# A change to a kernel

A Trainium2 kernel in Tile for eight cores. Each change is traced through the code before it is run; then its result is given, and at the end why.

## The inputs

From the reference program:

~~~python
D_MODEL = 2048
BATCH = 1
SEQ = 512
DEPTH = 2
GRID_W = 64
CTX_LEN = 256
EPS = 1e-6
CHUNK = 128
A_WIDTH = D_MODEL // 2
A_GROUPS = 8
A_GROUP_DIM = A_WIDTH // A_GROUPS
B_HEADS = 8
B_QK_DIM = 64
B_V_DIM = 2 * B_QK_DIM
B_QK_WIDTH = B_HEADS * 2 * B_QK_DIM
B_WIDTH = B_HEADS * B_V_DIM
Q_BLOCK = 128
ROPE_BASE = 10000.0
C_WIDTH = D_MODEL
C_CONV_W = 31
C_PAD = (C_CONV_W - 1) // 2
A_U_END = A_WIDTH
A_V_END = A_U_END + A_WIDTH
A_G_END = A_V_END + A_WIDTH
B_Q_END = A_G_END + B_QK_WIDTH
B_K_END = B_Q_END + B_QK_WIDTH
B_V_END = B_K_END + B_WIDTH
EVEN_IN = B_V_END + B_WIDTH
EVEN_MIX = A_WIDTH + B_WIDTH
ODD_IN = 3 * C_WIDTH
N_EVEN = (DEPTH + 1) // 2
N_ODD = DEPTH // 2
kernel_name = "hybrid_gmlp_diffattn_conformer_prefix_dit"
_first_inputs = setup_float32
~~~

The reference program's inputs, by name, type and shape, before any split over the cores:

~~~text
x: bfloat16 [1, 512, 2048]
c: bfloat16 [1, 2048]
ctx: bfloat16 [1, 256, 2048]
c_ctx: bfloat16 [2048]
e_norm_g: bfloat16 [1, 2048]
e_ada_w: bfloat16 [1, 2048, 6144]
e_ada_b: bfloat16 [1, 6144]
e_w_in: bfloat16 [1, 2048, 7168]
e_a_vnorm_g: bfloat16 [1, 1024]
e_a_ws: bfloat16 [1, 8, 128, 128]
e_a_bs: bfloat16 [1, 8, 128]
e_b_qnorm_g: bfloat16 [1, 64]
e_b_knorm_g: bfloat16 [1, 64]
e_b_lambda: bfloat16 [1, 4, 64]
e_b_onorm_g: bfloat16 [1, 128]
e_w_out: bfloat16 [1, 2048, 2048]
o_norm_g: bfloat16 [1, 2048]
o_ada_w: bfloat16 [1, 2048, 6144]
o_ada_b: bfloat16 [1, 6144]
o_w_in: bfloat16 [1, 2048, 6144]
o_dw_w: bfloat16 [1, 31, 2048]
o_dw_b: bfloat16 [1, 2048]
o_ln_g: bfloat16 [1, 2048]
o_ln_b: bfloat16 [1, 2048]
o_w_out: bfloat16 [1, 2048, 2048]
~~~

## The kernel

This version passes the check below. Parts that the changes do not touch are left out, as marked.

~~~python
import numpy as np
from concourse import bass, mybir
AF = mybir.ActivationFunctionType
OP = mybir.AluOpType
AX = mybir.AxisListType
BF, F32, F16, I32 = mybir.dt.bfloat16, mybir.dt.float32, mybir.dt.float16, mybir.dt.int32
ALL = ("core_a", "core_b", "hbm")
ENG = {mybir.EngineType.PE, mybir.EngineType.Activation, mybir.EngineType.DVE, mybir.EngineType.Pool, mybir.EngineType.SP}
P = 128
EPS = 1e-6
LAMBDA_INIT = 0.2
def input_shard_spec():
# ... lines 13 to 26 left out
    inv = 10000.0 ** (-np.arange(0, 32, 2, dtype=np.float32) / 32)
# ... lines 28 to 34 left out
def kernel(tc, ins, outs):
    nc = tc.nc
    out = outs[0]
    V, S, T, G = nc.vector, nc.scalar, nc.tensor, nc.gpsimd
    sync = nc.sync
    with (
        tc.tile_pool(name="cst", bufs=1) as cst,
        tc.tile_pool(name="big", bufs=1) as big,
        tc.tile_pool(name="ex", bufs=1) as ex,
        tc.tile_pool(name="wk", bufs=2) as wk,
        tc.psum_pool(name="ps", bufs=2) as ps,
    ):
        def psB(name):
            return ps.tile([P, 2, 512], F32, name=name, tag="B", bufs=2)
        def psS(name, dt=F32):
            n = 512 if dt == F32 else 1024
            return ps.tile([P, n], dt, name=name, tag="s", bufs=4)
        pid = sync.partition_id()
        own = bass.ds(pid * 256, 256)
# ... lines 54 to 56 left out
        def ada_b(dst, src, r0):
            for s in range(3):
                sync.dma_start(out=dst[r0 + 2 * s:r0 + 2 + 2 * s, :],
                               in_=src[0, bass.ds(pid * 256 + s * 2048, 256)].rearrange("(j c) -> j c", c=P))
# ... lines 61 to 63 left out
        xr = [xrt[:, i] for i in range(6)]
        xv = ins["x"][0].rearrange("(i p) d -> i p d", p=P)
        cv_ = ins["ctx"][0].rearrange("(i p) d -> i p d", p=P)
        ada = big.tile([P, 3, 16, 256], BF, name="ada", tag="ada")
        adav = ins["e_ada_w"][0].rearrange("(t p) (s d) -> s p t d", p=P, s=3)
        ident_d = nc.inline_tensor(np.eye(P, dtype=np.float32), name="ident_c")
        rope_d = nc.inline_tensor(rope_tables(), name="rope_c")
        idf = cst.tile([P, P], F32, name="idf")
        V.memset(se[:], 0.0)
# ... lines 73 to 84 stand in the diff
        w0v = ins["e_w_in"][0].rearrange("(t p) (s c) -> t p s c", p=P, s=7)
        w0s = ins["e_w_in"][0].rearrange("(t p) (s c) -> s p t c", p=P, s=7)
        w0b = big.tile([P, 3, 16, P], BF, name="w0b", tag="w0b")
        sb = cst.tile([P, P], BF, name="sb")
        V.memset(sb[:], 0.0)
        rope = cst.tile([P, 4, 2, 64], F32, name="rope")
        wsr = cst.tile([P, P], BF, name="wsr")
        small = [
# ... lines 93 to 99 left out
            (sb[8:10, :], row2(ins["o_norm_g"])),
            (sb[16:18, :], row2(ins["o_ln_g"])),
            (sb[18:20, :], row2(ins["o_ln_b"])),
            (sb[20:22, :], row2(ins["o_dw_b"])),
            (sb[22:23, :], ins["e_a_vnorm_g"][:, :]),
            (sb[32:94, :], ins["o_dw_w"][0].rearrange("k (j c) -> (k j) c", c=P)),
# ... lines 106 to 125 stand in the diff
        a0g = ex.tile([P, 8, 8], F32, name="a0g")
        st0m = ex.tile([P, 4], F32, name="st0m")
        st0g = ex.tile([P, 8, 4], F32, name="st0g")
        yam = ex.tile([P, 512], BF, name="yam")
        yag = ex.tile([P, 8, 512], BF, name="yag")
        ybm = [ex.tile([P, 256], BF, name=f"ybm{h}") for h in range(2)]
# ... lines 132 to 138 left out
        x1g = [ex.tile([P, 8, 512], BF, name=f"x1g{h}") for h in range(2)]
# ... lines 140 to 147 left out
        with tc.manual_schedule(engines=ENG), tc.collective(replica_groups=[list(range(8))], shared_outs=[d[:] for d in dests], sems=16) as cc:
            free_sems = list(cc.sems)
            def gather(dst, src):
                s = free_sems.pop()
                n = cc.remote_dma_broadcast_einops(dst, src[:], remote_sem=s, repeat="R p f -> S p R f")
                cc.wait_inc(s, n, acquire=[dst])
            def rsqrt(dst, src, shape):
                h = wk.tile(shape, F32, name="rs_h", tag="rs_h")
                ti = wk.tile(shape, I32, name="rs_i", tag="rs_i")
                t = wk.tile(shape, F32, name="rs_t", tag="rs_t")
                V.tensor_scalar(ti[:], src.bitcast(I32), 1, None, op0=OP.logical_shift_right)
                V.tensor_scalar(h[:], src, -0.5, None, op0=OP.mult)
                V.tensor_scalar(ti[:], ti[:], -1.0, 1597463007.0, op0=OP.mult, op1=OP.add)
                y = ti[:].bitcast(F32)
                for _ in range(2):
                    V.tensor_tensor(t[:], y, y, op=OP.mult)
                    V.tensor_tensor(t[:], t[:], h[:], op=OP.mult)
                    V.scalar_tensor_tensor(dst, t[:], 1.5, y, op0=OP.add, op1=OP.mult)
                    y = dst
            idb = cst.tile([P, P], BF, name="idb")
            idh = cst.tile([P, P], F16, name="idh")
            V.tensor_copy(idb[:], idf[:])
            V.tensor_copy(idh[:], idf[:])
            onesb = cst.tile([P, P], BF, name="onesb")
            onesf = cst.tile([P, P], F32, name="onesf")
            G.memset(onesb[:], 1.0)
# ... lines 174 to 193 stand in the diff
            T.transpose(pc[:, 0:32], sac[:], idf[0:32, 0:32])
            ch = cst.tile([P, 16, 4], F16, name="ch")
            pcv = pc[:, 0:32].rearrange("p (c t) -> p t c", c=2)
            V.tensor_copy(ch[:, :, 0:2], pcv)
            V.tensor_tensor(ch[:, :, 2:4], pcv, ch[:, :, 0:2], op=OP.subtract)
            psm = psS("psm", BF)
            T.transpose(psm[:, 0:32], se[:], idb[0:32, 0:32])
            sm = cst.tile([P, P], F32, name="sm")
            V.tensor_copy(sm[:, 0:8], psm[:, 0:8])
            def ada_mv(w, s, dst):
                for j in range(2):
# ... lines 205 to 211 stand in the diff
            m0 = cst.tile([P, 4, 2], F32, name="m0")
            pav = pa[:, 0:16].rearrange("p (m c) -> p m c", c=4)
            m0l = cst.tile([P, 4, 2], F32, name="m0l")
            V.tensor_copy(m0l[:], pav[:, :, 2:4])
            V.tensor_tensor(m0[:], pav[:, :, 0:2], m0l[:], op=OP.add)
            a0mv = a0m[:].rearrange("p (s j c) -> p s j c", s=2, j=2)
            for j in range(2):
                V.tensor_scalar(m0[:, j, :], m0[:, j, :], sm[:, 4 + j:5 + j], 1.0, op0=OP.add, op1=OP.add)
# ... lines 220 to 232 stand in the diff
                    gb = bc[:, g * 64:g * 64 + 64]
                    G.tensor_tensor(cg[:, :, g, :], rope[:, :, 0, :], gb.unsqueeze(1).broadcast_to([P, 4, 64]), op=OP.mult)
                    gv_ = gb.rearrange("p (h r f) -> p h r f", h=2, r=2)
                    so = sg[:, :, g, :].rearrange("p i (h r f) -> p i h r f", h=2, r=2)
                    rs = rope[:, :, 1, :].rearrange("p i (h r f) -> p i h r f", h=2, r=2)
# ... lines 238 to 241 left out
                lamt = cst.tile([P, 2, 64], F32, name="lamt")
# ... lines 243 to 245 left out
            bc = cst.tile([P, 512], F32, name="bc")
            bsb = cst.tile([P, P], F32, name="bsb")
            cg = cst.tile([P, 4, 2, 64], F32, name="cg")
            sg = cst.tile([P, 4, 2, 64], F32, name="sg")
            nlam = cst.tile([P, 1], F32, name="nlam")
            def lam_consts(lamt):
                lam2 = cst.tile([P, 2], F32, name="lam2")
                V.tensor_reduce(lam2[:], lamt[:], axis=AX.X, op=OP.add)
# ... lines 254 to 321 stand in the diff
            def src_qk(i):
                if i < 4:
                    return acc(i)[:, 0:256].rearrange("p (g d) -> p g d", d=64), slice(i * 4, i * 4 + 4)
                j = i - 4
                return cx[:, j * 256:j * 256 + 128].rearrange("p (g d) -> p g d", d=64), slice(16 + 2 * j, 18 + 2 * j)
            def ev_sq(i):
                s, sl = src_qk(i)
                n = s.shape[1]
                sq = wk.tile([P, 4, 64], F32, name="sqk", tag="f1k", bufs=7)
# ... lines 331 to 350 stand in the diff
                tq = wk.tile([P, 640], F16, name="tq", tag="tq", bufs=2)
                tqs[i] = tq
                tv = tq[:, 0:512].rearrange("p (g d) -> p g d", d=128)
                if i < 4:
                    Bm = wk.tile([P, 4, 64], F32, name="Bm", tag="f1k", bufs=7)
                    for g in range(2):
                        qv = qn[i][:, 2 * g:2 * g + 2].rearrange("p m (h r f) -> p m h r f", h=2, r=2)
                        bv = Bm[:, 2 * g:2 * g + 2].rearrange("p m (h r f) -> p m h r f", h=2, r=2)
                        sv = sg[:, i, g].rearrange("p (h r f) -> p h r f", h=2, r=2)
# ... lines 360 to 372 left out
            def rope_pe(i):
                tq = tqs[i]
                pq = psS("pq", F16)
                for g in range(0 if i < 4 else 2, 4):
                    T.transpose(pq[:, g * P:(g + 1) * P], tq[:, g * P:(g + 1) * P], idh[:])
                for m in range(2):
                    T.transpose(pq[0:64, (4 + m) * P:(5 + m) * P], tq[:, 512 + m * 64:576 + m * 64], idh[:])
                cs = slice(i * P, (i + 1) * P)
                if i < 4:
                    S.copy(QT[:, :, cs], pq[:, 0:256].rearrange("p (m c) -> p m c", m=2))
                V.tensor_copy(KT[:, :, cs], pq[:, 256:512].rearrange("p (m c) -> p m c", m=2))
# ... lines 384 to 402 stand in the diff
            QT = att[:, 0:1024].rearrange("p (m c) -> p m c", m=2)
# ... lines 404 to 517 stand in the diff
            def gmlp_norm():
                rv = cst.tile([P, 4], F32, name="rv")
                sv0 = cst.tile([P, 4], F32, name="sv0")
                V.tensor_reduce(sv0[:], st0g[:].rearrange("p r i -> p i r"), axis=AX.X, op=OP.add)
                V.tensor_scalar(sv0[:], sv0[:], 1.0 / 1024, EPS, op0=OP.mult, op1=OP.add)
                rsqrt(rv[:], sv0[:], [P, 4])
                G.tensor_tensor(vn[:], gv[:], rv[:].unsqueeze(2).broadcast_to([P, 4, P]), op=OP.mult)
            def gmlp_mix():
                pmx = psS("pmx")
# ... lines 527 to 542 stand in the diff
                V.tensor_tensor(m1[:], pov[:, :, 0], m1l[:], op=OP.add)
                V.scalar_tensor_tensor(a1[:], m1[:, 2:4], 1.0, sm[:, 8:10], op0=OP.add, op1=OP.mult)
                V.tensor_copy(sh1m[:], m1[:, 0:2])
                gather(sh1g[:], sh1m)
# ... lines 547 to 581 stand in the diff
            xoT = late[:, 0:1024].rearrange("p (j c) -> p j c", j=2)
            def odd_gate():
                for j in range(2):
                    V.tensor_scalar(dgt[:, j * P:(j + 1) * P], idf[:], m1[:, 4 + j:5 + j], None, op0=OP.mult)
                pgt = psS("pgt")
                T.matmul(pgt[:, 0:256], lhsT=onesf[:], rhs=dgt[:], start=True, stop=True)
                V.tensor_copy(gtb[:], pgt[:, 0:256])
            def x_own():
                for j in range(2):
                    px = psS("px", BF)
# ... lines 592 to 604 stand in the diff
            for h in range(2):
                hs = slice(h * 256, (h + 1) * 256)
                for j in range(2):
                    js = slice(j * P, (j + 1) * P)
                    for r in range(8):
                        T.matmul(px1[:, j, hs], lhsT=wo0[:, 8 + r, js], rhs=ybg[h][:, r, :], start=False, stop=(r == 7),
                                 skip_group_check=True)
# ... lines 612 to 633 left out
            for i in range(4):
                pr_ = psS("pr_", BF)
# ... lines 636 to 655 stand in the diff
                        T.matmul(dst[:, h * 256:(h + 1) * 256], lhsT=w1[:, s, t, j * P:(j + 1) * P],
                                 rhs=x1g[h][:, t // 2, (t % 2) * 256:(t % 2 + 1) * 256], start=(t == 0), stop=(t == 15))
            yp = [late[:, 9216:9760], late[:, 9760:10304]]
            for j in range(2):
                G.memset(yp[j][:, 0:15], 0.0)
                G.memset(yp[j][:, 527:542], 0.0)
# ... lines 662 to 747 left out
~~~

## The check

Each version is built for the chip and then run in the instruction-level simulator with its race detector on. The run must end, and the outputs must be finite and agree with the reference within bounds. A version can fail by a data race, a semaphore race, a deadlock, NaN or inf, wrong values, a read of memory that it has not written, or a refusal by the build. The simulator fills memory that was never written with NaN and refuses most reads of bytes that still belong to an earlier tile. Tile gives a tile its slot at its first write; tiles of one tag take their slots in the order in which the code first writes them, while other ready work may be reordered; a deadlock over slots is found when the kernel is built.

## Change 1, to the kernel above

~~~diff
--- before.py
+++ after.py
@@ -73,12 +73,11 @@
         sync.dma_start(out=sa[0:16, :], in_=ins["c"][0].rearrange("(t p) -> t p", p=P))
         sync.dma_start(out=sa[16:32, :], in_=ins["c_ctx"].rearrange("(t p) -> t p", p=P))
         sync.dma_start(out=idf[:], in_=ident_d[:, :])
-        sync.dma_start(out=xr[0], in_=xv[0])
         sync.dma_start(out=ada[:, 1], in_=adav[1][:, :, own])
         sync.dma_start(out=ada[:, 0], in_=adav[0][:, :, own])
         sync.dma_start(out=se[0:2, :], in_=row2(ins["e_norm_g"]))
         ada_b(se, ins["e_ada_b"], 2)
-        for i in range(1, 4):
+        for i in range(4):
             sync.dma_start(out=xr[i], in_=xv[i])
         rb = cst.tile([1, 640], BF, name="rb")
         w0a = big.tile([P, 16, 512], BF, name="w0a", tag="w0a")
@@ -106,20 +105,20 @@
         ]
         for t in range(16):
             sync.dma_start(out=w0a[:, t].rearrange("p (s c) -> p s c", s=4), in_=w0v[t][:, 3:7, hd])
+            if t == 3:
+                for i in range(2):
+                    sync.dma_start(out=xr[4 + i], in_=cv_[i])
             if t >= 4 and small:
                 d, sr = small.pop(0)
                 sync.dma_start(out=d, in_=sr)
-            if t == 8:
-                for i in range(2):
-                    sync.dma_start(out=xr[4 + i], in_=cv_[i])
         for d, sr in small:
             sync.dma_start(out=d, in_=sr)
+        ada_b(sb, ins["o_ada_b"], 10)
+        sync.dma_start(out=ada[:, 2], in_=adav[2][:, :, own])
         for s in (1, 0, 2):
             sync.dma_start(out=w0b[:, s], in_=w0s[s][:, :, hd])
-        ada_b(sb, ins["o_ada_b"], 10)
         xo = big.tile([P, 4, 256], BF, name="xo")
         sync.dma_start(out=xo[:], in_=ins["x"][0].rearrange("(i p) d -> p i d", p=P)[:, :, own])
-        sync.dma_start(out=ada[:, 2], in_=adav[2][:, :, own])
         wo0 = big.tile([P, 16, 256], BF, name="wo0")
         sync.dma_start(out=wo0[:], in_=ins["e_w_out"][0].rearrange("(t p) d -> p t d", p=P))
         a0m = ex.tile([P, 8], F32, name="a0m")
@@ -174,20 +173,19 @@
             G.memset(onesf[:], 1.0)
             ssx = cst.tile([P, 6, 2], F32, name="ssx")
             rx = cst.tile([P, 6], F32, name="rx")
-            dhl = [cst.tile([P, P], F16, name=f"dhl{i}") for i in range(6)]
+            xT = big.tile([P, 16, 768], BF, name="xT", tag="hi")
+            def x_T(i):
+                for h in range(2):
+                    pt = psS("pt", BF)
+                    for k in range(8):
+                        t = 8 * h + k
+                        T.transpose(pt[:, k * P:(k + 1) * P], xr[i][:, t * P:(t + 1) * P], idb[:])
+                    (S.copy if h == 0 else V.tensor_copy)(xT[:, 8 * h:8 * h + 8, i * P:(i + 1) * P],
+                                                          pt[:].rearrange("p (t c) -> p t c", c=P))
             def x_stats(i):
-                j1 = wk.tile([P, 1024], BF, name="junk1", tag="f2k", bufs=4)
-                j2 = wk.tile([P, 1024], BF, name="junk2", tag="f2k", bufs=4)
-                S.activation(j1[:], xr[i][:, 0:1024], AF.Square, accum_out=ssx[:, i, 0:1])
-                V.scalar_tensor_tensor(j2[:], xr[i][:, 1024:2048], 1.0, xr[i][:, 1024:2048], op0=OP.mult, op1=OP.mult,
-                                       accum_out=ssx[:, i, 1:2])
-            def x_diag(i0, n):
-                t = wk.tile([P, n], F32, name="xs_t", tag="xs_t")
-                V.tensor_tensor(t[:], ssx[:, i0:i0 + n, 0], ssx[:, i0:i0 + n, 1], op=OP.add)
-                V.tensor_scalar(t[:], t[:], 1.0 / 2048, EPS, op0=OP.mult, op1=OP.add)
-                rsqrt(rx[:, i0:i0 + n], t[:], [P, n])
-                for i in range(n):
-                    V.tensor_scalar(dhl[i0 + i][:], idh[:], rx[:, i0 + i:i0 + i + 1], None, op0=OP.mult)
+                for h in range(2):
+                    j1 = wk.tile([P, 1024], BF, name="junk1", tag="f2k", bufs=4)
+                    S.activation(j1[:], xr[i][:, h * 1024:(h + 1) * 1024], AF.Square, accum_out=ssx[:, i, h:h + 1])
             sac = cst.tile([32, P], F32, name="sac")
             S.activation(sac[:], sa[:], AF.Silu)
             pc = psS("pc")
@@ -205,7 +203,6 @@
                     for t in range(16):
                         T.matmul(dst[:, j * 4:j * 4 + 4], lhsT=w[:, s, t, j * P:(j + 1) * P], rhs=ch[:, t, :],
                                  start=(t == 0), stop=(t == 15))
-            x_stats(0)
             pa = psS("pa")
             ada_mv(ada, 1, pa[:, 0:8])
             ada_mv(ada, 0, pa[:, 8:16])
@@ -220,13 +217,27 @@
                 V.tensor_scalar(a0mv[:, 0, j, :], m0[:, j, :], sm[:, j:j + 1], None, op0=OP.mult)
                 V.tensor_scalar(a0mv[:, 1, j, :], m0[:, 2 + j, :], sm[:, 2 + j:3 + j], None, op0=OP.add)
             gather(a0g[:], a0m)
+            def bcast_rows(vec, name):
+                d = wk.tile([P, 2, 512], BF, name=name + "_d", tag="f2k", bufs=4)
+                vl = wk.tile([P, 4], F32, name=name + "_l", tag="vl")
+                vh = wk.tile([P, 4], BF, name=name + "_h", tag="vh")
+                V.tensor_copy(vh[:], vec[:, 0:4])
+                for i in range(4):
+                    V.tensor_scalar(d[:, 0, i * P:(i + 1) * P], idb[:], vec[:, i:i + 1], None, op0=OP.mult)
+                V.tensor_tensor(vl[:], vec[:, 0:4], vh[:], op=OP.subtract)
+                for i in range(4):
+                    V.tensor_scalar(d[:, 1, i * P:(i + 1) * P], idb[:], vl[:, i:i + 1], None, op0=OP.mult)
+                p = psS(name)
+                for q in range(2):
+                    T.matmul(p[:], lhsT=onesb[:], rhs=d[:, q, :], start=(q == 0), stop=(q == 1))
+                return p
             def bcast_consts():
                 pb = psS("pb")
                 T.matmul(pb[:], lhsT=onesb[0:1, :], rhs=rb[:, 0:512], start=True, stop=True)
                 pb2 = psS("pb2")
                 T.matmul(pb2[:, 0:P], lhsT=onesb[0:1, :], rhs=rb[:, 512:640], start=True, stop=True)
-                V.tensor_copy(bc[:], pb[:])
-                V.tensor_copy(bsb[:], pb2[:, 0:P])
+                S.copy(bc[:], pb[:])
+                S.copy(bsb[:], pb2[:, 0:P])
                 G.tensor_scalar(bc[:, 0:64], bc[:, 0:64], 0.125, None, op0=OP.mult)
                 G.tensor_scalar(bc[:, 384:512], bc[:, 384:512], 1.0 - LAMBDA_INIT, None, op0=OP.mult)
                 for g in range(2):
@@ -254,68 +265,158 @@
                 S.activation(lam2[:], lam2[:], AF.Exp)
                 V.tensor_tensor(nlam[:], lam2[:, 1:2], lam2[:, 0:1], op=OP.subtract)
                 V.tensor_scalar(nlam[:], nlam[:], -LAMBDA_INIT, None, op0=OP.add)
-            x_stats(1)
-            x_stats(2)
-            x_stats(3)
-            x_diag(0, 4)
-            hi = big.tile([P, 16, 512], F16, name="hi", tag="hi")
-            def make_h(t, rows, n, c):
-                pt = psS("pt")
-                for q, i in enumerate(rows):
-                    T.matmul(pt[:, q * P:(q + 1) * P], lhsT=xr[i][:, t * P:(t + 1) * P], rhs=dhl[i][:], start=True, stop=True)
-                r, j = t // 2, t % 2
-                av, sv = a0g[:, r, j * 2 + c:j * 2 + c + 1], a0g[:, r, 4 + j * 2 + c:5 + j * 2 + c]
-                hit = hi[:, t, :] if c == 0 else wk.tile([P, 256], F16, name="hic", tag="hic", bufs=3)[:]
-                lot = wk.tile([P, 512], F16, name="lot", tag="lot", bufs=3)
-                h32 = wk.tile([P, 512], F32, name="h32", tag="f2k", bufs=4)
-                S.activation(hit, pt[:, 0:n], AF.Identity, scale=av, bias=sv)
-                if c == 1 or t % 2 == 1:
-                    V.tensor_scalar(h32[:, 0:n], pt[:, 0:n], av, sv, op0=OP.mult, op1=OP.add)
-                else:
-                    S.activation(h32[:, 0:n], pt[:, 0:n], AF.Identity, scale=av, bias=sv)
-                V.tensor_tensor(lot[:, 0:n], h32[:, 0:n], hit, op=OP.subtract)
-                return hit, lot
+            x_T(0)
+            x_T(1)
+            x_T(2)
+            wring = x1g[0][:].rearrange("p r f -> p (r f)").bitcast(F16)
+            wcr = x1g[1][:].rearrange("p r f -> p (r f)").bitcast(F16)
+            w0bh = w0b[:].bitcast(F16)
+            inv = cst.tile([P, 6], F32, name="inv")
             qa = [psB("qa0"), psB("qa1")]
+            sh4 = cst.tile([P, 16, 4], F16, name="sh4")
             def acc(i):
                 return qa[i // 2][:, i % 2, :]
-            LAG = 5
-            hl = {}
+            def a_of(t, c):
+                r, j = t // 2, t % 2
+                return a0g[:, r, j * 2 + c:j * 2 + c + 1]
+            def wprime(t):
+                o = (t % 4) * 768
+                wh, wl = wring[:, o:o + 512], wring[:, o + 512:o + 768]
+                V.tensor_scalar(wh, w0a[:, t, :], a_of(t, 0), None, op0=OP.mult)
+                V.scalar_tensor_tensor(wl, w0a[:, t, 0:256], a_of(t, 0), wh[:, 0:256], op0=OP.mult, op1=OP.subtract)
+                return wh, wl
+            def wprime_c(t):
+                o = (t % 4) * 384
+                wh, wl = wcr[:, o:o + 256], wcr[:, o + 256:o + 384]
+                S.activation(wh, w0a[:, t, 128:384], AF.Copy, scale=a_of(t, 1))
+                V.scalar_tensor_tensor(wl, w0a[:, t, 128:256], a_of(t, 1), wh[:, 0:128], op0=OP.mult, op1=OP.subtract)
+                return wh, wl
+            def pass_x(t, rows):
+                wh, wl = wp[t]
+                for i in rows:
+                    T.matmul(acc(i), lhsT=xT[:, t, i * P:(i + 1) * P], rhs=wh, start=(t == 0), stop=False)
+                for i in rows:
+                    T.matmul(acc(i)[:, 0:256], lhsT=xT[:, t, i * P:(i + 1) * P], rhs=wl, start=False, stop=False)
+            def pass_c(u):
+                wh, wl = wpc[u]
+                for i in range(2):
+                    xs = xT[:, u, (4 + i) * P:(5 + i) * P]
+                    o = cx[:, i * 256:(i + 1) * 256]
+                    T.matmul(o, lhsT=xs, rhs=wh, start=(u == 0 and i == 0), stop=False, skip_group_check=True)
+                    T.matmul(o[:, 0:128], lhsT=xs, rhs=wl, start=False, stop=False, skip_group_check=True)
+            def sh_w(t, secs):
+                for q in secs:
+                    w = w0a[:, t, q * P:(q + 1) * P] if q < 4 else w0b[:, q - 4, t, :]
+                    T.matmul(pw7[:, q * 4:q * 4 + 4], lhsT=w, rhs=sh4[:, t, :], start=(t == 0 and q == 0), stop=(t == 15),
+                             skip_group_check=True)
+            shc = cst.tile([P, 7, 2], F32, name="shc")
+            shl = cst.tile([P, 7, 2], F32, name="shl")
+            sh3 = cst.tile([P, 7, 2, 3], F16, name="sh3")
+            shr = cst.tile([3, 9 * P], F16, name="shr")
+            ir = cst.tile([3, 6 * P], F16, name="ir")
+            def split3(dst, col, pat):
+                h, l = pat
+                for x in h:
+                    V.tensor_copy(dst(x), col)
+                V.tensor_tensor(dst(l), col, dst(h[0]), op=OP.subtract)
+            def sh_rows(q0, q1, secs, c0):
+                pq = pw7[:, q0 * 4:q1 * 4].rearrange("p (s m c) -> p s m c", m=2, c=2)
+                V.tensor_copy(shl[:, q0:q1], pq[:, :, 1, :])
+                V.tensor_tensor(shc[:, q0:q1], pq[:, :, 0, :], shl[:, q0:q1], op=OP.add)
+                split3(lambda x: sh3[:, q0:q1, :, x], shc[:, q0:q1], ((0, 2), 1))
+                pr = psS("psr", F16)
+                for n, (q, c) in enumerate(secs):
+                    T.transpose(pr[0:3, n * P:(n + 1) * P], sh3[:, q, c, :], idh[:])
+                S.copy(shr[:, c0:c0 + len(secs) * P], pr[0:3, 0:len(secs) * P])
+            def x_rstd():
+                t = wk.tile([P, 6], F32, name="xs_t", tag="xs_t")
+                V.tensor_tensor(t[:], ssx[:, :, 0], ssx[:, :, 1], op=OP.add)
+                V.tensor_scalar(t[:], t[:], 1.0 / 2048, EPS, op0=OP.mult, op1=OP.add)
+                rsqrt(rx[:], t[:], [P, 6])
+                V.tensor_tensor(inv[:], t[:], rx[:], op=OP.mult)
+                i3 = cst.tile([P, 6, 3], F16, name="i3")
+                split3(lambda x: i3[:, :, x], inv[:], ((0, 1), 2))
+                pr = psS("pir", F16)
+                for i in range(6):
+                    T.transpose(pr[0:3, i * P:(i + 1) * P], i3[:, i, :], idh[:])
+                S.copy(ir[:], pr[0:3, 0:6 * P])
+                for lo, n, g, r0 in ((0, 4, 4, 0), (16, 2, 2, 4)):
+                    v = rexp[:, lo:lo + n * g].rearrange("p (i g) -> p i g", g=g)
+                    V.tensor_copy(v, rx[:, r0:r0 + n].unsqueeze(2).broadcast_to([P, n, g]))
+                V.scalar_tensor_tensor(r2e[:], rexp[:], 1.0 / 64, rexp[:], op0=OP.mult, op1=OP.mult)
+                prx = bcast_rows(rx, "prx")
+                S.copy(rxb[:], prx[:])
+            rexp = cst.tile([P, 20], F32, name="rexp")
+            r2e = cst.tile([P, 20], F32, name="r2e")
+            rxb = wcr[:, 1536:2560].bitcast(F32)
+            LAG = 4
+            wp, wpc = {}, {}
             cx = psS("cx")
-            for t in range(2):
-                hl[t] = make_h(t, (0, 1, 2, 3), 512, 0)
+            pw7 = psS("pw7")
+            wp[0] = wprime(0)
+            wp[1] = wprime(1)
+            sh4v = sh4[:].rearrange("p (r j) c -> p r j c", j=2)
+            shg = a0g[:, :, 4:8].rearrange("p r (j c) -> p r j c", c=2)
+            V.tensor_copy(sh4v[:, :, :, 0:2], shg)
+            V.tensor_tensor(sh4v[:, :, :, 2:4], shg, sh4v[:, :, :, 0:2], op=OP.subtract)
             for t in range(16 + LAG):
                 if t + 2 < 16:
-                    hl[t + 2] = make_h(t + 2, (0, 1, 2, 3), 512, 0)
+                    wp[t + 2] = wprime(t + 2)
                 u = t - LAG
                 if -1 <= u < 15:
-                    hl[16 + u + 1] = make_h(u + 1, (4, 5), 256, 1)
-                if t < 16:
-                    hit, lot = hl[t]
+                    wpc[u + 1] = wprime_c(u + 1)
+                if t == 0:
+                    pass_x(0, (0, 1, 2))
+                    x_T(3)
+                    pass_x(0, (3,))
+                elif t < 16:
+                    pass_x(t, (0, 1, 2, 3))
+                if u >= 0:
+                    pass_c(u)
+                if t == 2:
+                    x_T(4)
+                if t == 3:
+                    x_T(5)
+                if t < 6:
+                    x_stats(t)
+                if t == 6:
+                    x_rstd()
+                if t == 7:
+                    lamt = bcast_consts()
+                if t == 8:
+                    lam_consts(lamt)
+                    pw = psS("pw", BF)
+                    T.transpose(pw[:, 0:P], wsr[:], idb[:])
+                    T.transpose(pw[:, P:2 * P], sb[:], idb[:])
+                    wsT = cst.tile([P, P], BF, name="wsT")
+                    S.copy(wsT[:], pw[:, 0:P])
+                    S.copy(sm[:, 8:P], pw[:, P + 8:2 * P])
+                if 4 <= t < 12:
+                    for q in range(2):
+                        sh_w(2 * (t - 4) + q, range(4))
+                if t == 9:
+                    pg = psS("pg")
+                    ada_mv(ada, 2, pg[:, 0:8])
+                    gt0 = cst.tile([P, 2], F32, name="gt0")
+                    pgv = pg[:, 0:8].rearrange("p (j c) -> p j c", c=4)
+                    gtl = cst.tile([P, 2], F32, name="gtl")
+                    V.tensor_tensor(gtl[:], pgv[:, :, 2], sm[:, 6:8], op=OP.add)
+                    V.tensor_tensor(gt0[:], pgv[:, :, 0], gtl[:], op=OP.add)
+                if t == 13:
+                    sh_rows(0, 4, ((0, 0), (1, 0), (2, 0), (3, 0), (1, 1), (2, 1)), 0)
+                if 12 <= t < 16:
+                    for q in range(4):
+                        tt = 4 * (t - 12) + q
+                        sh_w(tt, (5, 4, 6))
+                        S.activation(w0bh[:, :, tt, :], w0b[:, :, tt, :], AF.Copy, scale=a_of(tt, 0))
+                if t == 15:
                     for i in range(4):
-                        rs = slice(i * P, (i + 1) * P)
-                        T.matmul(acc(i), lhsT=hit[:, rs], rhs=w0a[:, t, :], start=(t == 0), stop=False)
-                    for i in range(4):
-                        rs = slice(i * P, (i + 1) * P)
-                        T.matmul(acc(i)[:, 0:256], lhsT=lot[:, rs], rhs=w0a[:, t, 0:256], start=False, stop=(t == 15))
-                if u >= 0:
-                    hit, lot = hl[16 + u]
-                    for i in range(2):
-                        rs = slice(i * P, (i + 1) * P)
-                        o = cx[:, i * 256:(i + 1) * 256]
-                        T.matmul(o, lhsT=hit[:, rs], rhs=w0a[:, u, 128:384], start=(u == 0 and i == 0), stop=False, skip_group_check=True)
-                        T.matmul(o[:, 0:128], lhsT=lot[:, rs], rhs=w0a[:, u, 128:256], start=False, stop=(u == 15), skip_group_check=True)
-                if t == 0:
-                    x_stats(4)
-                if t == 1:
-                    x_stats(5)
-                if t == 2:
-                    x_diag(4, 2)
-                if t == 8:
-                    lamt = bcast_consts()
-                if t == 12:
-                    lam_consts(lamt)
+                        T.matmul(acc(i), lhsT=ir[:, i * P:(i + 1) * P], rhs=shr[:, 0:512], start=False, stop=True)
+            for i in range(2):
+                T.matmul(cx[:, i * 256:(i + 1) * 256], lhsT=ir[:, (4 + i) * P:(5 + i) * P], rhs=shr[:, 512:768], start=False, stop=True,
+                         skip_group_check=True)
             v16 = cst.tile([P, 6, P], F16, name="v16")
-            gbg = cst.tile([P, 4, P], F32, name="gbg")
+            gbg = wring[:, 3072:4096].bitcast(F32).rearrange("p (i c) -> p i c", i=4)
             ssk = cst.tile([P, 20], F32, name="ssk")
             rk = cst.tile([P, 20], F32, name="rk")
             qn = {}
@@ -331,20 +432,22 @@
                 S.activation(sq[:, 0:n], s, AF.Square)
                 V.tensor_reduce(ssk[:, sl], sq[:, 0:n], axis=AX.X, op=OP.add)
             def ev_rs(sl):
-                V.tensor_scalar(ssk[:, sl], ssk[:, sl], 1.0 / 64, EPS, op0=OP.mult, op1=OP.add)
+                V.tensor_tensor(ssk[:, sl], ssk[:, sl], r2e[:, sl], op=OP.mult)
+                V.tensor_scalar(ssk[:, sl], ssk[:, sl], EPS, None, op0=OP.add)
                 rsqrt(rk[:, sl], ssk[:, sl], [P, sl.stop - sl.start])
+                V.tensor_tensor(rk[:, sl], rk[:, sl], rexp[:, sl], op=OP.mult)
             def ev_qn(i):
                 s, sl = src_qk(i)
                 n = s.shape[1]
-                qn[i] = cst.tile([P, 4, 64], F32, name=f"qn{i}")
+                qn[i] = cst.tile([P, n, 64], F32, name=f"qn{i}")
                 V.tensor_tensor(qn[i][:, 0:n], s, rk[:, sl].unsqueeze(2).broadcast_to([P, n, 64]), op=OP.mult)
             def ev_v(i):
                 if i < 4:
-                    S.copy(v16[:, i, :], acc(i)[:, 256:384])
-                    S.activation(gbg[:, i, :], acc(i)[:, 384:512], AF.Silu)
+                    S.activation(v16[:, i, :], acc(i)[:, 256:384], AF.Copy, scale=rx[:, i:i + 1])
+                    S.activation(gbg[:, i, :], acc(i)[:, 384:512], AF.Silu, scale=rx[:, i:i + 1])
                     G.tensor_tensor(gbg[:, i, :], gbg[:, i, :], bc[:, 384:512], op=OP.mult)
                 else:
-                    S.copy(v16[:, i, :], cx[:, (i - 4) * 256 + 128:(i - 4) * 256 + 256])
+                    S.activation(v16[:, i, :], cx[:, (i - 4) * 256 + 128:(i - 4) * 256 + 256], AF.Copy, scale=rx[:, i:i + 1])
             tqs = {}
             def rope_dve(i):
                 R = wk.tile([P, 4, 64], F32, name="R", tag="f1k", bufs=7)
@@ -384,19 +487,12 @@
                 S.copy(KL[:, :, cs], pq[0:64, 512:768].rearrange("p (m c) -> p m c", m=2))
             ado = big.tile([P, 3, 16, 256], BF, name="ado", tag="ada")
             adov = ins["o_ada_w"][0].rearrange("(t p) (s d) -> s p t d", p=P, s=3)
-            pg = psS("pg")
-            ada_mv(ada, 2, pg[:, 0:8])
-            gt0 = cst.tile([P, 2], F32, name="gt0")
-            pgv = pg[:, 0:8].rearrange("p (j c) -> p j c", c=4)
-            gtl = cst.tile([P, 2], F32, name="gtl")
-            V.tensor_tensor(gtl[:], pgv[:, :, 2], sm[:, 6:8], op=OP.add)
-            V.tensor_tensor(gt0[:], pgv[:, :, 0], gtl[:], op=OP.add)
-            for s in (1, 0, 2):
-                sync.dma_start(out=ado[:, s], in_=adov[s][:, :, own])
             w1 = big.tile([P, 3, 16, 256], BF, name="w1", tag="xr")
             w1v = ins["o_w_in"][0].rearrange("(t p) (s d) -> s p t d", p=P, s=3)
             for s in (0, 1, 2):
                 sync.dma_start(out=w1[:, s], in_=w1v[s][:, :, own])
+            for s in (1, 0, 2):
+                sync.dma_start(out=ado[:, s], in_=adov[s][:, :, own])
             wo1 = big.tile([P, 16, 256], BF, name="wo1", tag="w0b")
             sync.dma_start(out=wo1[:], in_=ins["o_w_out"][0].rearrange("(t p) d -> p t d", p=P))
             att = big.tile([P, 7168], F16, name="att", tag="w0a")
@@ -404,114 +500,132 @@
             prs = [att[:, 4096 + 768 * i:4864 + 768 * i] for i in range(4)]
             KT = att[:, 1024:2560].rearrange("p (m c) -> p m c", m=2)
             KL = att[0:64, 2560:4096].rearrange("p (m c) -> p m c", m=2)
-            def fill(dst, sec, t0, t1):
+            def fill(dst, q, t0, t1):
                 for t in range(t0, t1):
-                    T.matmul(dst[:], lhsT=w0b[:, sec, t, :], rhs=hi[:, t, 0:512], start=(t == 0), stop=(t == 15))
-            for i in range(6):
-                ev_sq(i)
-            ev_rs(slice(0, 20))
+                    T.matmul(dst[:], lhsT=w0bh[:, q - 4, t, :], rhs=xT[:, t, 0:512], start=(t == 0), stop=False)
+                if t1 == 16:
+                    c0 = 768 + (q - 4) * P
+                    T.matmul(dst[:], lhsT=shr[:, c0:c0 + P], rhs=ir[:, 0:512], start=False, stop=True)
             pv = psS("pv")
             for t in range(16):
                 for i in range(4):
-                    T.matmul(pv[:, i * P:(i + 1) * P], lhsT=hi[:, t, i * P:(i + 1) * P], rhs=w0b[:, 1, t, :],
-                             start=(t == 0 and i == 0), stop=(t == 15), skip_group_check=True)
+                    T.matmul(pv[:, i * P:(i + 1) * P], lhsT=xT[:, t, i * P:(i + 1) * P], rhs=w0bh[:, 1, t, :],
+                             start=(t == 0 and i == 0), stop=False, skip_group_check=True)
+            for i in (0, 1, 2, 3, 4, 5):
+                ev_sq(i)
+            ev_rs(slice(0, 20))
+            sh_rows(4, 7, ((4, 0), (5, 0), (6, 0)), 768)
+            for i in range(4):
+                T.matmul(pv[:, i * P:(i + 1) * P], lhsT=ir[:, i * P:(i + 1) * P], rhs=shr[:, 768 + P:768 + 2 * P], start=False, stop=True,
+                         skip_group_check=True)
+            gv = cst.tile([P, 4, P], F32, name="gv")
+            ugm = wcr[:, 2560:3584].bitcast(F32)
+            gsq = wk.tile([P, 4, P], F32, name="gsq", tag="f2k", bufs=4)
+            pu = psS("pu")
+            fill(pu, 4, 0, 8)
+            ev_qn(4)
+            rope_dve(4)
             ev_v(4)
             ev_v(5)
+            ev_qn(5)
+            rope_dve(5)
+            rope_pe(4)
+            ev_qn(0)
+            rope_dve(0)
+            fill(pu, 4, 8, 12)
+            rope_pe(5)
+            for i in range(4):
+                S.activation(gv[:, i, :], pv[:, i * P:(i + 1) * P], AF.Gelu, scale=rx[:, i:i + 1])
+                S.activation(gsq[:, i, :], gv[:, i, :], AF.Square, accum_out=st0m[:, i:i + 1])
+            gather(st0g[:], st0m)
+            fill(pu, 4, 12, 16)
+            ev_qn(1)
+            rope_dve(1)
+            rope_pe(0)
+            um = wk.tile([P, 512], F32, name="um", tag="f2k", bufs=4)
+            V.tensor_tensor(um[:], pu[:], rxb[:], op=OP.mult)
+            S.activation(ugm[:], um[:], AF.Gelu)
+            pgl = psS("pgl")
+            fill(pgl, 6, 0, 6)
+            ev_qn(2)
+            rope_dve(2)
+            rope_pe(1)
+            fill(pgl, 6, 6, 12)
+            ev_qn(3)
+            rope_dve(3)
             for i in range(4):
                 ev_v(i)
-            for i in (4, 5, 0, 1, 2, 3):
-                ev_qn(i)
-            rope_dve(4)
-            rope_dve(5)
-            rope_dve(0)
-            pu = psS("pu")
-            fill(pu, 0, 0, 8)
-            rope_pe(4)
-            rope_pe(5)
-            gv = cst.tile([P, 4, P], F32, name="gv")
-            S.activation(gv[:].rearrange("p a b -> p (a b)"), pv[:], AF.Gelu)
-            gsq = wk.tile([P, 4, P], F32, name="gsq", tag="f2k", bufs=4)
-            G.tensor_tensor(gsq[:], gv[:], gv[:], op=OP.mult)
-            rope_dve(1)
-            rope_pe(0)
-            V.tensor_reduce(st0m[:], gsq[:], axis=AX.X, op=OP.add)
-            gather(st0g[:], st0m)
-            fill(pu, 0, 8, 16)
-            ugm = cst.tile([P, 512], F32, name="ugm")
-            rope_pe(1)
-            S.activation(ugm[:], pu[:], AF.Gelu)
-            rope_dve(2)
-            pgl = psS("pgl")
-            fill(pgl, 2, 0, 8)
             rope_pe(2)
-            rope_dve(3)
-            fill(pgl, 2, 8, 16)
+            fill(pgl, 6, 12, 16)
+            sgg = wk.tile([P, 512], F32, name="sgg", tag="f2k", bufs=4)
+            V.tensor_tensor(sgg[:], pgl[:], rxb[:], op=OP.mult)
+            S.activation(sgg[:], sgg[:], AF.Silu)
+            G.tensor_tensor(ugm[:], ugm[:], sgg[:], op=OP.mult)
             rope_pe(3)
-            sgg = wk.tile([P, 512], F32, name="sgg", tag="f2k", bufs=4)
-            S.activation(sgg[:], pgl[:], AF.Silu)
-            G.tensor_tensor(ugm[:], ugm[:], sgg[:], op=OP.mult)
-            pw = psS("pw", BF)
-            T.transpose(pw[:, 0:P], wsr[:], idb[:])
-            T.transpose(pw[:, P:2 * P], sb[:], idb[:])
-            wsT = cst.tile([P, P], BF, name="wsT")
-            V.tensor_copy(wsT[:], pw[:, 0:P])
-            V.tensor_copy(sm[:, 8:P], pw[:, P + 8:2 * P])
-            def scores(qt, m):
+            nl2 = cst.tile([P, 2], F32, name="nl2")
+            G.memset(nl2[:, 0:1], 1.0)
+            G.tensor_copy(nl2[:, 1:2], nlam[:])
+            sums = {}
+            def scores_pe(qt, m):
                 qs = slice(qt * P, (qt + 1) * P)
                 sc = psB("sc")
                 for k0, k1, o in ((0, 512, sc[:, 0, :]), (512, 768, sc[:, 1, 0:256])):
                     T.matmul(o, lhsT=QT[:, m, qs], rhs=KT[:, m, k0:k1], start=True, stop=False)
                     T.matmul(o, lhsT=QT[0:64, m, qs], rhs=KL[:, m, k0:k1], start=False, stop=True)
-                scf = sc[:].rearrange("p a b -> p (a b)")[:, 0:768]
+                return sc[:].rearrange("p a b -> p (a b)")[:, 0:768]
+            def scores_ev(qt, m, scf):
                 nm = wk.tile([P, 1], F32, name="nm", tag="nm", bufs=4)
                 V.tensor_reduce(nm[:], scf, axis=AX.X, op=OP.max, negate=True)
-                pr = prs[(qt * 2 + m) % 4]
-                sums = wk.tile([P, 1], F32, name="sums", tag="sums", bufs=4)
-                S.activation(pr, scf, AF.Exp, bias=nm[:], accum_out=sums[:])
-                return pr, sums
-            def diag_w(sums2):
+                if m == 0:
+                    sums[qt] = wk.tile([P, 2], F32, name="sums", tag="sums", bufs=4)
+                S.activation(prs[(qt * 2 + m) % 4], scf, AF.Exp, bias=nm[:], accum_out=sums[qt][:, m:m + 1])
+            def scores(qt, m):
+                scores_ev(qt, m, scores_pe(qt, m))
+            def diag_w(qt):
                 dg = wk.tile([P, 2, P], F16, name="dg", tag="dg")
+                rc = wk.tile([P, 2], F32, name="rc", tag="rc", bufs=4)
+                V.reciprocal(rc[:], sums[qt][:])
+                V.tensor_tensor(rc[:], rc[:], nl2[:], op=OP.mult)
                 for m in range(2):
-                    rc = wk.tile([P, 1], F32, name="rc", tag="rc", bufs=4)
-                    V.reciprocal(rc[:], sums2[m][:])
-                    if m == 1:
-                        V.tensor_tensor(rc[:], rc[:], nlam[:], op=OP.mult)
-                    V.tensor_scalar(dg[:, m, :], idh[:], rc[:], None, op0=OP.mult)
+                    V.tensor_scalar(dg[:, m, :], idh[:], rc[:, m:m + 1], None, op0=OP.mult)
                 return dg
             osb = {}
             sso = cst.tile([P, 4], F32, name="sso")
             rso = cst.tile([P, 4], F32, name="rso")
-            def mix(qt, pm, dg):
+            eps_t = cst.tile([P, 1], F32, name="eps_t")
+            G.memset(eps_t[:], EPS)
+            PTs = {}
+            def mix(qt, dg):
                 PT = wk.tile([P, 768], F16, name="PT", tag="PT")
-                for k0, k1 in ((0, 4), (4, 6)):
+                PTs[qt] = PT
+                for c in range(2):
                     pp = psS("pp")
-                    for kt in range(k0, k1):
+                    for kt in range(3 * c, 3 * c + 3):
                         for m in range(2):
-                            T.matmul(pp[:, (kt - k0) * P:(kt - k0 + 1) * P], lhsT=pm[m][:, kt * P:(kt + 1) * P], rhs=dg[:, m, :],
-                                     start=(m == 0), stop=(m == 1))
-                    if k0 == 0:
-                        V.tensor_copy(PT[:, 0:512], pp[:])
-                    else:
-                        S.copy(PT[:, 512:768], pp[:, 0:256])
-                return PT
-            def pvmul(qt, PT):
+                            T.matmul(pp[:, (kt - 3 * c) * P:(kt - 3 * c + 1) * P], lhsT=prs[(qt * 2 + m) % 4][:, kt * P:(kt + 1) * P],
+                                     rhs=dg[:, m, :], start=(m == 0), stop=(m == 1))
+                    (V.tensor_copy if c == 0 else S.copy)(PT[:, c * 384:(c + 1) * 384], pp[:, 0:384])
+            def pvmul(qt):
                 po = psS("po")
                 for kt in range(6):
-                    T.matmul(po[:, 0:P], lhsT=PT[:, kt * P:(kt + 1) * P], rhs=v16[:, kt, :], start=(kt == 0), stop=(kt == 5))
+                    T.matmul(po[:, 0:P], lhsT=PTs[qt][:, kt * P:(kt + 1) * P], rhs=v16[:, kt, :], start=(kt == 0), stop=(kt == 5))
                 osb[qt] = wk.tile([P, P], F32, name="osb", tag="osb", bufs=4)
                 oj = wk.tile([P, P], F32, name="oj", tag="oj")
                 S.activation(oj[:], po[:, 0:P], AF.Square, accum_out=sso[:, qt:qt + 1])
                 V.tensor_copy(osb[qt][:], po[:, 0:P])
-            def finish(h):
+            ybs = {}
+            def finish_a(h):
                 sl = slice(2 * h, 2 * h + 2)
-                V.tensor_scalar(sso[:, sl], sso[:, sl], 1.0 / 128, EPS, op0=OP.mult, op1=OP.add)
-                rsqrt(rso[:, sl], sso[:, sl], [P, 2])
+                S.activation(rso[:, sl], sso[:, sl], AF.Ln, scale=1.0 / 128, bias=eps_t[:])
+                S.activation(rso[:, sl], rso[:, sl], AF.Exp, scale=-0.5)
+                for q in range(2):
+                    qt = 2 * h + q
+                    ybs[qt] = wk.tile([P, P], BF, name="yb", tag="yb", bufs=4)
+                    V.scalar_tensor_tensor(ybs[qt][:], osb[qt][:], rso[:, qt:qt + 1], gbg[:, qt, :], op0=OP.mult, op1=OP.mult)
+            def finish_b(h):
                 py = psS("py", BF)
                 for q in range(2):
-                    qt = 2 * h + q
-                    yb = wk.tile([P, P], BF, name="yb", tag="yb")
-                    V.scalar_tensor_tensor(yb[:], osb[qt][:], rso[:, qt:qt + 1], gbg[:, qt, :], op0=OP.mult, op1=OP.mult)
-                    T.transpose(py[:, q * P:(q + 1) * P], yb[:], idb[:])
+                    T.transpose(py[:, q * P:(q + 1) * P], ybs[2 * h + q][:], idb[:])
                 V.tensor_copy(ybm[h][:], py[:, 0:256])
                 gather(ybg[h], ybm[h])
             vn = cst.tile([P, 4, P], F16, name="vn")
@@ -527,16 +641,16 @@
                 for n in range(4):
                     T.matmul(pmx[:, n * P:(n + 1) * P], lhsT=vn[:, n, :], rhs=wsT[:], start=True, stop=True)
                 m2 = wk.tile([P, 4, P], F32, name="m2", tag="f2k", bufs=4)
-                V.scalar_tensor_tensor(m2[:], pmx[:].rearrange("p (n q) -> p n q", n=4), sm[:, 22:23],
-                                       bsb[:].unsqueeze(1).broadcast_to([P, 4, P]), op0=OP.mult, op1=OP.add)
-                V.tensor_tensor(yam[:], m2[:].rearrange("p n q -> p (n q)"), ugm[:], op=OP.mult)
+                S.activation(m2[:], pmx[:].rearrange("p (n q) -> p n q", n=4), AF.Copy, scale=sm[:, 22:23])
+                G.tensor_tensor(m2[:], m2[:], bsb[:].unsqueeze(1).broadcast_to([P, 4, P]), op=OP.add)
+                G.tensor_tensor(yam[:], m2[:].rearrange("p n q -> p (n q)"), ugm[:], op=OP.mult)
                 gather(yag[:], yam)
             m1 = cst.tile([P, 6], F32, name="m1")
             a1 = cst.tile([P, 2], F32, name="a1")
-            def odd_ada():
-                po_ = psS("po_")
-                for s in range(3):
-                    ada_mv(ado, s, po_[:, s * 8:s * 8 + 8])
+            po_ = None
+            def odd_ada(s):
+                ada_mv(ado, s, po_[:, s * 8:s * 8 + 8])
+            def odd_fin():
                 pov = po_[:, 0:24].rearrange("p (m c) -> p m c", c=4)
                 m1l = cst.tile([P, 6], F32, name="m1l")
                 V.tensor_tensor(m1l[:], pov[:, :, 2], sm[:, 10:16], op=OP.add)
@@ -547,35 +661,25 @@
             dgw = big.tile([P, 62, P], BF, name="dgw", tag="hi")
             def taps(k0, k1):
                 for k in range(k0, k1):
-                    if k % 3 == 2:
-                        S.activation(dgw[:, k, :], idb[:], AF.Copy, scale=sm[:, 32 + k:33 + k])
-                    else:
-                        V.tensor_scalar(dgw[:, k, :], idb[:], sm[:, 32 + k:33 + k], None, op0=OP.mult)
-            pms = {}
-            sms = {}
-            for qt in range(5):
-                if qt < 4:
-                    a_ = scores(qt, 0)
-                    b_ = scores(qt, 1)
-                    pms[qt] = (a_[0], b_[0])
-                    sms[qt] = (a_[1], b_[1])
-                if qt == 0:
-                    gmlp_norm()
-                if qt == 1:
-                    gmlp_mix()
-                if qt > 0:
-                    if qt == 1:
-                        dgs = diag_w(sms[0])
-                    PT = mix(qt - 1, pms[qt - 1], dgs)
-                    if qt < 4:
-                        dgs = diag_w(sms[qt])
-                    pvmul(qt - 1, PT)
-                    if qt == 2:
-                        finish(0)
-                    if qt == 3:
-                        odd_ada()
-                    if qt == 4:
-                        finish(1)
+                    G.tensor_scalar(dgw[:, k, :], idb[:], sm[:, 32 + k:33 + k], None, op0=OP.mult)
+            def w0ya(j):
+                for r in range(8):
+                    T.matmul(px1[:, j, :], lhsT=wo0[:, r, j * P:(j + 1) * P], rhs=yag[:, r, :], start=(r == 0), stop=False,
+                             skip_group_check=True)
+            scores(0, 0)
+            scores(0, 1)
+            gmlp_norm()
+            po_ = psS("po_")
+            odd_ada(1)
+            dg = diag_w(0)
+            scores(1, 0)
+            gmlp_mix()
+            taps(0, 4)
+            odd_ada(0)
+            odd_ada(2)
+            mix(0, dg)
+            scores(1, 1)
+            odd_fin()
             late = big.tile([P, 12288], BF, name="late", tag="ada")
             gtb = late[:, 8192:8704].bitcast(F32)
             dgt = late[:, 8704:9216].bitcast(F32)
@@ -592,13 +696,31 @@
                     for i in range(4):
                         T.transpose(px[:, i * P:(i + 1) * P], xo[:, i, j * P:(j + 1) * P], idb[:])
                     V.tensor_copy(xoT[:, j, :], px[:, 0:512])
+            taps(4, 18)
+            pvmul(0)
+            dg = diag_w(1)
+            scores(2, 0)
+            mix(1, dg)
+            scores(2, 1)
+            pvmul(1)
+            dg = diag_w(2)
+            scores(3, 0)
+            mix(2, dg)
+            finish_a(0)
+            scores(3, 1)
+            finish_b(0)
+            taps(18, 36)
+            pvmul(2)
+            px1 = psB("px1")
+            w0ya(0)
+            dg = diag_w(3)
+            mix(3, dg)
+            w0ya(1)
+            pvmul(3)
+            finish_a(1)
             x_own()
-            taps(0, 62)
-            px1 = psB("px1")
-            for j in range(2):
-                js = slice(j * P, (j + 1) * P)
-                for r in range(8):
-                    T.matmul(px1[:, j, :], lhsT=wo0[:, r, js], rhs=yag[:, r, :], start=(r == 0), stop=(r == 7))
+            finish_b(1)
+            taps(36, 62)
             x1b = late[:, 1024:2048].rearrange("p (j c) -> p j c", j=2)
             sqx = late[:, 2048:3072].rearrange("p (j c) -> p j c", j=2)
             pst = psS("pst")
@@ -636,20 +758,6 @@
                 for j in range(2):
                     T.transpose(pr_[:, j * P:(j + 1) * P], x1b[:, j, i * P:(i + 1) * P], idb[:])
                 V.tensor_copy(x1r[:, i, :], pr_[:, 0:256])
-            def bcast_rows(vec, name):
-                d = wk.tile([P, 2, 512], BF, name=name + "_d", tag="f2k", bufs=4)
-                vl = wk.tile([P, 4], F32, name=name + "_l", tag="vl")
-                vh = wk.tile([P, 4], BF, name=name + "_h", tag="vh")
-                V.tensor_copy(vh[:], vec[:])
-                for i in range(4):
-                    V.tensor_scalar(d[:, 0, i * P:(i + 1) * P], idb[:], vec[:, i:i + 1], None, op0=OP.mult)
-                V.tensor_tensor(vl[:], vec[:], vh[:], op=OP.subtract)
-                for i in range(4):
-                    V.tensor_scalar(d[:, 1, i * P:(i + 1) * P], idb[:], vl[:, i:i + 1], None, op0=OP.mult)
-                p = psS(name)
-                for q in range(2):
-                    T.matmul(p[:], lhsT=onesb[:], rhs=d[:, q, :], start=(q == 0), stop=(q == 1))
-                return p
             def proj(dst, s, j):
                 for h in range(2):
                     for t in range(16):
~~~

### Trace

1. Hunks in order.
 - Input DMAs are reordered: `xr[0]`, `cv_`, `ada[:, 2]`, `ada_b(sb, ...)`.
 - `dhl` and `x_diag` go. `xT` (tag `hi`, 24576 B against 16384) and `x_T` (tag `s`) come, and `x_stats` moves to ScalarE.
 - `bcast_rows` moves up.
 - The projection is rewritten: `wring`, `wcr`, `w0bh`, `pw7`, `sh3`, `shr`, `ir`, `rexp`, `rxb`.
 - `gbg` and `ugm` move into `x1g`.
 - Evacuations gain `rx` scales, and `ado` is loaded after `w1`.
 - Attention is split into `scores_pe`/`scores_ev`, `diag_w`, `mix`, `finish_a`, `finish_b`.
 - Taps go to GpSimd, `odd_ada` is split, and `px1` is started earlier.

2. Algebra. The old operand was h = x·rx·a + sh. The new accumulator is x@(aW) + inv·(sh@W), later multiplied by `rx`. `inv = t*rx` with rx = t^-1/2 gives sqrt(t) = 1/rx, so the product restores sh@W. `i3` holds (h, h, l) and `sh3` holds (h, l, h). A K=3 matmul gives hh + hl + lh, with only l·l lost. The values agree.

3. Indices. `a0m` is (s j c), so `a0g[:, :, 4:8]` as (j c) is the shift, and `a_of` picks j*2+c of the scale. `sh4` columns are hi x, hi ctx, lo x, lo ctx; `sh_rows` reads (s m c) with m=1 as lo. The first `shr` blocks are q, k, v, g for x (0:512), then k, v for ctx (512:768), matching `w0a[:, t, 128:384]`. The blocks at 768 are u, v, g; `fill` uses 768+(q-4)*128 and `pv` uses 896:1024. The width 9*128 = 1152 suffices.

4. Ring slots. `wring` slot is (t%4)*768, so 0, 768, 1536, 2304, ending at 3072; `gbg` takes 3072:4096, which is 512 fp32. `wcr` slots end at 1536, `rxb` takes 1536:2560 and `ugm` 2560:3584. No overlap. At t=0 `wprime(2)` takes slot 2; at t=2 `wprime(4)` takes slot 0, whose reader `pass_x(0)` stands earlier in the code. At t=3 u=-1 makes `wprime_c(0)`; at t=18 u=14 makes `wprime_c(15)`; t=19 consumes it.

5. PSUM bits. Does a start wipe a partial sum? Each `acc(i)` is a whole bank with start at t=0. `cx` starts only at u=0, i=0; by the zero-region rule of the Trainium skill's PSUM page the other columns have clear bits and overwrite first. `pw7` starts at t=0, q=0; sections 5, 4, 6 first write at t=12 with `start` false onto clear bits. `pv` follows the same pattern. `psr` and `pir` are separate tiles. The sums hold.

6. Does the in-place `S.activation(w0bh[:, :, tt, :], w0b[:, :, tt, :])` spoil `sh_w`? `sh_w(tt, (5, 4, 6))` reads those bytes just before it in the same loop body, and input and output are both 2 bytes at equal positions. Tile's access history orders the overwrite behind the matmul.

7. Slots of tag `s` (4). `cx` and `pw7` are first written at t=4, after `x_T(5)` at t=3. Two slots then rotate through pir, prx, pb, pb2, pw, pg and psr, each drained before the next pair needs it. After the loop cx, pw7 and pv are held and `psr` takes the fourth; its copy and the `pw7` reads precede `pu`. The `cx` readers `ev_qn(4)`, `ev_v(4)`, `ev_v(5)`, `ev_qn(5)` all precede `rope_pe(4)`. `po_` is held until `odd_fin`, with three slots left for pmx and pp. Tag `B`: qa readers end with `ev_qn(3)`/`ev_v(3)`, before `scores(0, 0)`; `px1` follows `scores(3, 1)`. No cycle appears.

8. Big tags. `dgw` follows `xT`, whose last read is `fill(pgl, 6, 12, 16)`, ahead of `taps(0, 4)`. `att` follows `w0a`, last read by `wprime_c(15)`. `late` follows `ado`, last read by `odd_ada(2)`. `w1` follows `xr`, last read by `x_stats(5)`. Loading `ado` behind `w1` adds only a delay.

9. Space. Added: 8192 + 2304 + 1536 + 512 (yb) and several hundred bytes. Removed: dhl 1536, gbg 2048, ugm 2048, hic 1536, lot 3072, qn 1024. The net is about 2 KiB; the total cannot be formed from the printed lines.

10. Operand rules. GpSimd's new operands (`m2`, `bsb`, `ugm`, `dgw`, `sm`, `nlam`) are SBUF. VectorE reads one PSUM tensor each in `um`, `sgg` and `shc`. bf16 against fp16 in a matmul occurred before, as `hit` with `w0a`. Statistics stay fp32.

11. Attention. `prs[(qt*2+m)%4]`: `scores(2, 0)` and `scores(2, 1)` reuse slots 0 and 1 after `mix(0, dg)`; `scores(3, 0)` reuses slot 2 after `mix(1, dg)`. `nl2` is (1, nlam), so `diag_w` equals the old pair. `finish_a` computes exp(-0.5·ln(var+EPS)), which is the rsqrt. `po_ = None` is rebound before `odd_ada(1)` is called, so the closure sees the tile.

12. `x1g` is a gather destination that other cores write. Can one write land while scratch is still in use? The ring, `rxb` and `ugm` are read before this core's `yam` or `ybm[0]` is sent, and a peer's x1 needs `yag` and `ybg[0]`, so those reads precede. `gbg[:, 2:4]` differs: `finish_a(1)` reads it after `finish_b(0)` has sent `ybm[0]`. A peer that could send its first half after `ybg[0]` alone could overwrite these bytes. That send, and whatever it depends on, is among the left-out lines 612 to 633, and whether a ready signal covers local accesses of `dst` is not printed. The Trainium skill does not say. This stays open.

13. Corrected order check for step 12: the reading core still runs mix(3), `pvmul(3)` and `finish_a(1)` after its own `finish_b(0)`. A peer, running the same program, also issues these before its own first-half `px1` matmuls on the in-order TensorE. Equal cores would therefore seldom overlap there, though that is timing, not a semaphore.

14. Weighing. Algebra, indices, bits and slots close. The riskiest new access is `gbg` in `x1g[0]`; the nearest closing line is the `ybs` multiply in `finish_a(1)`, issued before the first-half `px1` loop on every core. The printed lines do not establish a fault there, so the forecast is a pass, with a data race on `x1g[0]` as the main risk.

Verdict before the run: it passes the check (chance of passing: 58 in 100).

### Result

The version failed with a data race.

~~~text
concourse.bass_interp.WorkerRaceCondition: Worker process crashed during simulation: 1 (exit code 1), 2 (exit code 1), 3 (exit code 1), 4 (exit code 1), 5 (exit code 1), 6 (exit code 1), 7 (exit code 1)
Worker 1 raised bass_rust.RaceCondition: Multi-core race on x1g0_194: prior op issued by core 0, current op issued by core 7 (detected on core 0)
WRITE(x1g0_194) without proper synchronization with prior op READ(x1g0_194) which is core 0 DVE instruction #229, but this WRITE is only synchronized with core 0 DVE instructions through #221.
Prior Instruction I-1736 : DVE TensorScalarPtr wait:S[Activation_88]>=123 out=[dt.bfloat16@yb_1735_set:[[128, 128], [1, 128]]] in=[dt.float32@osb_1678_set:[[128, 128], [1, 128]], dt.float32@rso_1324_set+2:[[4, 128], [1, 1]], dt.float32@x1g0_194_set+1792:[[2048, 128], [1, 128]]] op0=AluOpType.mult reverse0=False op1=AluOpType.mult reverse1=False apply_transpose=False is_tensor_scalar_addr=False is_scalar_tensor_tensor=True is_tensor_tensor_scan=False negate_second_output=False  update:S[DVE_88]++1 layer=timed_kernel
Current Instruction I-1810 :  PL RemoteDMABroadcastHostgenTriggerAnt wait:S[Activation_88]>=126 out=[dt.bfloat16@x1g0_194_set:[[4096, 128], [1, 4096]]] in=[dt.bfloat16@x1m0_192_set:[[512, 128], [1, 512]]] contiguous_bytes=1024 remote_sem=110 remote_sem_name=collective_9_88 local_sem_update=SyncUpdate(sync_type='semaphore', id=132, ant_name='DMAHOSTGEN3_88', update_mode='sem-add-imm', update_value=16, update_reg=None) src_stride_d=0 src_stride_i=262144 src_stride_j=0 dst_stride_s=1024 dst_stride_i=262144 dst_stride_j=0 dim_i=128 dim_j=1 dst_shared=False cce=0 cce_dtype=0 replica_group_size=8 po [cut]
Prior Instruction Traceback:
File "kernel.py", line 720, in kernel
finish_a(1)
File "kernel.py", line 624, in finish_a
V.scalar_tensor_tensor(ybs[qt][:], osb[qt][:], rso[:, qt:qt + 1], gbg[:, qt, :], op0=OP.mult, op1=OP.mult)
~~~

## Trying a fix

Step 12 found it: the READ by DVE #229 is `finish_a(1)` taking `gbg[:, 2]` (+1792) from `x1g0_194`. Core 7's broadcast is ordered only after #221. Blocks 2 and 3 need `x1g[1]`, whose senders likely first need `ybg[1]`; `wcr[:, 3584:4096]` is free.

~~~diff
--- before.py
+++ after.py
@@ -417,5 +417,5 @@
                          skip_group_check=True)
             v16 = cst.tile([P, 6, P], F16, name="v16")
-            gbg = wring[:, 3072:4096].bitcast(F32).rearrange("p (i c) -> p i c", i=4)
+            gbg = [(wring if i < 2 else wcr)[:, 3072 + 256 * i:3328 + 256 * i].bitcast(F32) for i in range(4)]
             ssk = cst.tile([P, 20], F32, name="ssk")
             rk = cst.tile([P, 20], F32, name="rk")
@@ -445,6 +445,6 @@
                 if i < 4:
                     S.activation(v16[:, i, :], acc(i)[:, 256:384], AF.Copy, scale=rx[:, i:i + 1])
-                    S.activation(gbg[:, i, :], acc(i)[:, 384:512], AF.Silu, scale=rx[:, i:i + 1])
-                    G.tensor_tensor(gbg[:, i, :], gbg[:, i, :], bc[:, 384:512], op=OP.mult)
+                    S.activation(gbg[i], acc(i)[:, 384:512], AF.Silu, scale=rx[:, i:i + 1])
+                    G.tensor_tensor(gbg[i], gbg[i], bc[:, 384:512], op=OP.mult)
                 else:
                     S.activation(v16[:, i, :], cx[:, (i - 4) * 256 + 128:(i - 4) * 256 + 256], AF.Copy, scale=rx[:, i:i + 1])
@@ -622,5 +622,5 @@
                     qt = 2 * h + q
                     ybs[qt] = wk.tile([P, P], BF, name="yb", tag="yb", bufs=4)
-                    V.scalar_tensor_tensor(ybs[qt][:], osb[qt][:], rso[:, qt:qt + 1], gbg[:, qt, :], op0=OP.mult, op1=OP.mult)
+                    V.scalar_tensor_tensor(ybs[qt][:], osb[qt][:], rso[:, qt:qt + 1], gbg[qt], op0=OP.mult, op1=OP.mult)
             def finish_b(h):
                 py = psS("py", BF)
~~~

Blocks 0 and 1 feed `ybm[0]`, blocks 2 and 3 feed `ybm[1]`, so each read precedes the send that releases its `x1g` half. The moved blocks occupy 3584:4096 of `wcr`, directly after `ugm`, and add no bytes. Shapes stay [128, 128]. The remaining risks are a different order in the left-out sends and a later fault hidden by this race; a pass is likely. Chance of passing: 84 in 100.

The patched version passed the check.

The run confirms that the split layout passes the check; it was not run on a chip. The patch cures the race: each `gbg` read now feeds the `ybm` half that the overwriting send needs. It gives up nothing of the change. "Blocks 2 and 3 need `x1g[1]`" is too strong: a `cst` tile would be safe from peers too, at 1024 bytes a partition for these two blocks. The clause on the senders' need was a guess at left-out lines, marked likely; the clean run agrees with it, but the sends are not printed.

## Why change 1 failed

The rule, from `gather` and the reported race: a read must come before some send or signal that waits for it and that the overwriting write needs, directly or through other cores. `cc.wait_inc(s, n, acquire=[dst])` makes this core's later reads and writes of `dst` wait, and holds back no peer's write. Before the change `gbg` was a `cst` tile, which no peer writes.

The bytes overlapped and no wait ordered them, so core skew on a chip could replace gate values with x1 data (not run).

The trace in hindsight. Step 12 found the right buffer and the right window, then left the matter open. Step 13 leans on a line that is beside the point: a peer's TensorE queue orders that peer's own work and says nothing about core 0's DVE. The step itself called this timing, yet step 14 took the `ybs` multiply in `finish_a(1)` as the nearest closing line and forecast a pass. That is the deciding slip: "issued before the first-half `px1` loop on every core" is an order within each core and closes nothing between two cores.

The printed loop `for h in range(2)` with `ybg[h]` shows that the matmuls of half 0 ask nothing of `ybm[1]`. Asking which send of core 0 next depends on the late `gbg` reads gives `ybm[1]`, so `x1g[0]` cannot hold blocks 2 and 3. The patched version keeps blocks 0 and 1 there, because `finish_a(0)` reads them for `ybm[0]`. The slot counts of step 4 and the safe verdict of step 12 on the ring, `rxb` and `ugm` hold.

To carry over. When scratch is placed in a gather destination, find for each last read a send or signal of this core that waits for that read and that the peer's overwriting write waits for, directly or through other cores. Program order on the peer does not replace it.
